# A change to a kernel

A Trainium2 kernel in raw Bass. Each change is traced through the code before it is run; then its result is given, and at the end why.

## The inputs

From the reference program:

~~~python
D_MODEL = 1024
BATCH = 1
SEQ = 256
DEPTH = 2
N_META = 16
D_ATTN = 512
D_REC = 512
D_MIX = D_ATTN + D_REC
ATTN_HEADS = 4
ATTN_HEAD_DIM = 64
V_HEAD_DIM = 2 * ATTN_HEAD_DIM
ROPE_DIM = ATTN_HEAD_DIM // 4
ROPE_THETA = 500000.0
REC_BLOCKS = 8
REC_BLOCK_DIM = D_REC // REC_BLOCKS
CONV_WIDTH = 4
LRU_C = 8.0
D_FF = -(-8 * D_MODEL // (3 * 256)) * 256
Q_BLOCK = 128
EPS = 1e-6
N_IN = 3 * D_ATTN + 2 * D_REC
GRID_W = 64
CTX_LEN = 256
NEG_INF = -1e30
MIX_WIDTH = D_MODEL
A_GROUPS = 4
A_CHUNK = 128
A_WIDTH = MIX_WIDTH // 2
A_GDIM = A_WIDTH // A_GROUPS
B_HEADS = 8
B_WIDTH = MIX_WIDTH - A_WIDTH
B_HDIM = B_WIDTH // B_HEADS
NA_ROWS = 8
NA_COLS = 16
NA_QCB = NA_COLS
NA_KCB = 2 * NA_COLS
C_HEADS = 16
C_KV_HEADS = 4
C_HDIM = D_MODEL // C_HEADS
C_QBLOCK = 128
ROPE_THETA_2 = 10000.0
D_FF_2 = 2816
CONV_W = 3
N_EVEN = (DEPTH + 1) // 2
N_ODD = DEPTH // 2
IN_AB = 2 * A_WIDTH + 3 * B_WIDTH
IN_C = (C_HEADS + 2 * C_KV_HEADS) * C_HDIM
_drawn_inputs = setup_inputs
def setup_inputs(seed=0):
    out = dict(first_inputs(seed))
    for name, value in second_inputs(seed + 1).items():
        if name != "x":
            out[name + "_2"] = value
    return out
def setup_inputs(seed=0):
    import zlib
    import numpy as np
    out = dict(_drawn_inputs(seed))
    spreads = {}
    factors = {'q_norm_g': 5.636,
     'k_norm_g': 4.985,
     'lambda_q2': 4.035,
     'subln_g': 3.866,
     'b_rg': 8.0,
     'b_ig': 8.0,
     'rec_norm_g': 3.589,
     'norm_ffn_g': 3.559,
     'a_b_s_2': 46.448,
     'a_v_g_2': 64.0,
     'b_rpb_2': 64.0,
     'c_q_g_2': 64.0,
     'c_k_g_2': 64.0,
     'conv_b_2': 52.867,
     'ctx_2': 3.201,
     'c_ctx_2': 3.305,
     'b_ada_2': 8.0,
     'norm_g_2': 6.278}
    for name, (base, spread) in spreads.items():
        noise = np.random.default_rng([zlib.crc32(name.encode()), seed]).standard_normal(out[name].shape)
        drawn = base * np.exp(spread * noise) if base else spread * noise
        out[name] = __import__('jax').numpy.asarray(drawn.astype(out[name].dtype))
    for name, factor in factors.items():
        out[name] = (out[name] * factor).astype(out[name].dtype)
    return out
~~~

## The kernel

This version passes the check below. Parts that the changes do not touch are left out, as marked.

~~~python
import math
from contextlib import ExitStack
import numpy as np
import concourse.bass as bass
from concourse import mybir
F32 = mybir.dt.float32
F32R = mybir.dt.float32r
ACT = mybir.ActivationFunctionType
ALU = mybir.AluOpType
AX_X = mybir.AxisListType.X
P = 128
D = 1024
KD = D // P
META = 16
SEQ = 256
CTX = 256
T1 = META + SEQ
T2 = SEQ + CTX
FF = 2816
# ... lines 20 to 25 stand in the diff
def rotation(half, width, dims):
    m = np.zeros((P, P), np.float32)
    for base in range(0, P, width):
        for d in range(half):
            m[base + half + d, base + d] = -1.0
# ... lines 31 to 42 left out
def rope_tables_second():
    t = np.arange(SEQ)
    inv = (np.float32(10000.0) ** (-np.arange(16, dtype=np.float32) / np.float32(16))).astype(np.float32)
    rows = (t // 64).astype(np.float32)[:, None] * inv
    cols = (t % 64).astype(np.float32)[:, None] * inv
# ... lines 48 to 51 left out
def constant_columns():
    ident = np.eye(P, dtype=np.float32)
    ones = np.ones((P, P), np.float32)
    bones = np.kron(np.eye(2, dtype=np.float32), np.ones((64, 64), np.float32))
    both = np.concatenate([ident, ones, bones], 1)
# ... lines 57 to 60 left out
    first = np.concatenate([c1, s1, causal, rotation(8, 64, 16)], 1)
# ... lines 62 to 64 left out
    c0 = np.clip(qc - 8, 0, 48)
# ... lines 66 to 88 left out
def program(nc, hT, ctxT, params, lamv, wgate, wsb, rpb, c_both, c_first, c_second,
            w_in1, w_out1, w_gu1, w_dn1, w_ada, w_in2, w_out2, w_qkv, w_outc, w_up2, w_dn2, out):
    ctx = ExitStack()
    with ctx:
        def sb(name, cols, dt=F32):
            return ctx.enter_context(nc.sbuf_tensor(name, [P, cols], dt))
        sems = {}
        def S(name):
            if name not in sems:
                sems[name] = ctx.enter_context(nc.semaphore(name))
            return sems[name]
        TH = T1 + CTX
# ... lines 101 to 104 left out
        WH_t = sb("WH_t", 2 * CH, F32R)
        WL_t = sb("WL_t", 2 * CH, F32R)
        Y = sb("Y", 4096)
        tmp = sb("tmp", 5200)
        cboth = sb("cboth", 384)
        cphase = sb("cphase", 2080)
        par = sb("par", NPARAM)
        small = sb("small", 64)
        ada = sb("ada", 2 * 96)
# ... lines 114 to 119 stand in the diff
        AL_t = sb("AL_t", FH * 512, F32R)
        PA = ctx.enter_context(nc.psum_tensor("PA", [P, 4, 512], F32))
        PB = ctx.enter_context(nc.psum_tensor("PB", [P, 4, 512], F32))
        def tiles(t, start, n, width):
            return t[:, start:start + n * width].rearrange("p (n w) -> p n w", w=width)
        H = tiles(H_t, 0, KD, TH)
# ... lines 126 to 133 stand in the diff
        ident, ones, bones = cboth[:, 0:128], cboth[:, 128:256], cboth[:, 256:384]
        adav = tiles(ada, 0, 48, 4)
        def pcol(name, i=0, n=1):
            c = PARAM[name][0] + i
            return par[:, c:c + n]
# ... lines 139 to 152 left out
        total = {}
        def take(key, n):
            base = total.get(key, 0)
            total[key] = base + n
# ... lines 157 to 178 stand in the diff
        H2 = H[:, :, META:TH]
        prj1 = tiles(big, 0, 20, T1)
        prj2 = tiles(big, 0, 20, 512)
        lins = []
        def linear(*a, **k):
            L = Linear(*a, **k)
            if lins:
                lins[-1].next = L
            lins.append(L)
            return L
        plan = []
        class Norm:
            def __init__(self, kind, l, T, src, groups, after):
                self.kind, self.l, self.T, self.src, self.groups, self.after = kind, l, T, src, groups, after
                n = KD * len(groups)
                self.q0 = take("n_sq", KD)
                self.r0 = take("n_rt", 1)
                self.x0 = take("n_xn", n if kind == "pre" else 0)
                self.xr0 = take("x_ready", n if kind == "pre" else 0)
# ... lines 198 to 228 stand in the diff
            else:
# ... lines 230 to 245 stand in the diff
        F0 = 1536 + 4 * T1
        glu_g = [tmp[:, F0 + j * T1:F0 + (j + 1) * T1] for j in range(2)]
        glu_p = [tmp[:, F0 + (2 + j) * T1:F0 + (3 + j) * T1] for j in range(2)]
        conv = [[tmp[:, F0 + (2 * j + x) * 512:F0 + (2 * j + x + 1) * 512] for x in range(2)] for j in range(2)]
        def tapv(l, t):
            return pcol(("fcw", l), t * 2 * FT, 2 * FT)
        def biasv(l):
            return pcol(("fcb", l), 0, 2 * FT)
# ... lines 254 to 294 left out
        raw_loaded = [S(f"raw_loaded{i}") for i in range(RAW)]
        raw_done = [S(f"raw_done{i}") for i in range(RAW)]
        def repeat(eng, n, step, body):
            groups = n // step
# ... lines 299 to 302 left out
            else:
                groups = 0
            for s in range(groups * step, n):
                body(0, s)
        def first(i, s, n):
            return isinstance(i, int) and s < n
        def before_norm(eng, idx):
# ... lines 310 to 313 left out
            if what == "linear":
                if prev.kind == "add":
                    eng.wait_ge(S("of_dve"), prev.d0 + prev.n * prev.outs)
                else:
                    eng.wait_ge(S("of_act"), prev.a0 + prev.n * prev.outs)
# ... lines 319 to 325 left out
        def _(sp):
            sp.dma_start(par[:, :], params).then_inc(S("par_loaded"), 16)
            sp.dma_start(tmp[:, 4096:4096 + LAM_COLS], lamv).then_inc(S("par_loaded"), 16)
            sp.dma_start(cboth[:, :], c_both).then_inc(S("cboth_loaded"), 16)
            sp.dma_start(H1, hT.rearrange("(k p) t -> p k t", p=P)).then_inc(S("hT_loaded"), 16)
            sp.dma_start(H2[:, :, SEQ:T2], ctxT.rearrange("(k p) t -> p k t", p=P)).then_inc(S("ctx_loaded"), 16)
            nf = c_first.shape[1]
            def load(i, s, L, which):
# ... lines 334 to 347 stand in the diff
                        for which in range(L.mul):
                            load(i, s, L, which)
                    repeat(sp, L.n, L.step, body)
                    if L is lins[0]:
                        sp.dma_start(cphase[:, 0:nf], c_first).then_inc(S("cfirst_loaded"), 16)
                        sp.dma_start(cphase[:, nf:nf + 1024], wgate).then_inc(S("cfirst_loaded"), 16)
            sp.wait_ge(S("post"), total["post"])
            sp.dma_start(out.rearrange("(k p) t -> p k t", p=P), H2[:, :, 0:SEQ]).then_inc(S("stored"), 16)
# ... lines 356 to 374 stand in the diff
                            elif L.kind in ("add", "conv"):
                                pe.wait_ge(S("of_dve"), L.d0 + o - 3 + i * (L.outs * L.step))
                            elif oo == 0:
                                pe.wait_ge(S("of_act"), L.a0 + s - 1 + i * L.step)
# ... lines 379 to 401 stand in the diff
                    pe.wait_ge(S("n_sq"), n.q0 + k + 1)
                    pe.matmul(PB[:, 0, 0:n.T], ones, sqb[k % 2][:, 0:n.T], start=(k == 0),
                              stop=(k == KD - 1)).then_inc(S("n_sum"), 1)
            def mix1_pe(pe, l):
                ps = [PB[:, :, 0:T1], PA[:, :, 0:T1]]
# ... lines 407 to 550 left out
            def mix3_pe(pe, xr0):
# ... lines 552 to 574 left out
                def scores(u):
# ... lines 576 to 578 left out
                    r = slice(64 * c, 64 * c + 64)
                    pe.matmul(PA[:, u % 2, :], prj2[r, j, b * 128:(b + 1) * 128], prj2[r, 8 + j // 4, :],
                              start=True, stop=True).then_inc(S("a3_s"), 1)
                def value(v, kb):
# ... lines 583 to 589 stand in the diff
                    linear_pe(x)
                elif what == "norm":
                    norm_pe(x)
                elif what == "mix1":
# ... lines 594 to 598 left out
        @block.vector
        def _(dve):
            count = [0]
            def link(ins):
# ... lines 603 to 663 stand in the diff
            def norm_dve(n):
                T = n.T
                dve.wait_ge(S("n_rt"), n.r0 + 1)
                link(dve.reciprocal(rt[:, 0:T], rt[:, 0:T]))
# ... lines 668 to 674 left out
                for j in range(len(items)):
                    k, g = items[j]
                    a, b = n.groups[g][:2]
                    if n.kind == "pre" and j >= 4:
                        dve.wait_ge(S("x_ready"), n.xr0 + j - 3)
# ... lines 680 to 693 left out
            def low(n, items, xnv, j):
                k, g = items[j]
                a, b, _, shift = n.groups[g]
                dve.wait_ge(S("n_hi"), n.x0 + j + 1)
                if shift is None:
                    dve.tensor_tensor(XL[:, k, a:b], xnv(j), XHf[:, k, a:b], ALU.subtract).then_inc(S("x_ready"), 1)
                else:
# ... lines 701 to 706 stand in the diff
                last = dve.tensor_tensor_reduce(sc[:, 0:64], tmp[:, a:a + 64], tmp[:, a + 64:a + 128], 1.0, 0.0,
                                                ALU.mult, ALU.add, lsum[:, j:j + 1])
                link(last)
            dve.tensor_scalar(cqg8, pcol("cqg"), 0.125, None, ALU.mult).then_inc(S("lam_dot"), 1)
# ... lines 711 to 724 left out
            link(dve.tensor_scalar(p, z2, 1.0 / 17, None, ALU.mult))
            for c in (15, 13, 11, 9, 7, 5, 3):
                link(dve.scalar_tensor_tensor(p, p, 1.0 / c, z2, ALU.add, ALU.mult))
            link(dve.scalar_tensor_tensor(p, p, 1.0, z, ALU.add, ALU.mult))
# ... lines 729 to 738 stand in the diff
                for l in range(2):
                    for v in range(2):
                        def m(what):
                            c = ((l * 2 + v) * 5 + what) * 8
# ... lines 743 to 751 left out
            def mix1_dve(l):
                groups = [prj1[:, 0:4, :], prj1[:, 4:8, :]]
                SQ, RT, TM = [sp1(0), sp1(1)], [sp1(2), sp1(3)], sp1(4)
                ps = [PB[:, :, 0:T1], PA[:, :, 0:T1]]
# ... lines 756 to 782 left out
                def combine(u):
# ... lines 784 to 792 left out
                    dve.scalar_tensor_tensor(m1_A[b][0:nq, 0:nk], m1_P[b][0:nq, 1, 0:nk], rr[b][0:nq, 1:2],
                                             m1_A[b][0:nq, 0:nk], ALU.mult, ALU.add).then_inc(S("at_a"), 1)
# ... lines 795 to 804 left out
                dve.tensor_tensor(XL[:, 0:4, 0:T1], OB, XHf[:, 0:4, 0:T1], ALU.subtract).then_inc(S("x_ready"), 1)
# ... lines 806 to 836 left out
                dve.tensor_tensor(XL[:, 4:8, 0:T1], U, XHf[:, 4:8, 0:T1], ALU.subtract).then_inc(S("x_ready"), 1)
            def mix2_dve(xr0):
# ... lines 839 to 845 left out
                dve.tensor_tensor(VA, VA, g_mu.unsqueeze(1).to_broadcast([P, 4, 512]), ALU.subtract).then_inc(S("g_vc"), 1)
# ... lines 847 to 852 left out
                def low2(g):
                    dve.wait_ge(S("g_hi"), g + 1)
                    dve.tensor_tensor(XL[:, g, :], g_s[g % 2], XHf[:, g, :], ALU.subtract).then_inc(S("x_ready"), 1)
                for g in range(4):
                    dve.wait_ge(S("g_m"), g + 1)
                    if g >= 2:
                        dve.wait_ge(S("x_ready"), xr0 + g - 1)
# ... lines 860 to 868 left out
            def attend(name, T0, U, width, xr0, place):
# ... lines 870 to 875 left out
                def norm(u):
# ... lines 877 to 881 left out
                def lowv(v):
                    k, row, col = place(v)
                    dve.wait_ge(S("a_hi"), T0 // 2 + v + 1)
                    dve.tensor_tensor(XL[row:row + 64, k, col:col + 256], PB[row:row + 64, v % 2, 0:256],
                                      XHf[row:row + 64, k, col:col + 256], ALU.subtract).then_inc(S("x_ready"), 1)
# ... lines 887 to 893 left out
            def mix3_dve(xr0):
                for g in range(3):
                    src, nt, T = m3_group(g)
                    SQ, RT, TM = m3_SQ(g), m3_RT(g), m3_TM(g)
                    ps = m3_ps(g)
# ... lines 899 to 924 left out
        @block.scalar
        def _(act):
            count = [0]
            def link(ins):
# ... lines 929 to 982 stand in the diff
            def norm_act(n, idx):
                T = n.T
                before_norm(act, idx)
                for k in range(KD):
                    if k >= 2:
                        act.wait_ge(S("n_sum"), n.q0 + k - 1)
                    act.activation(sqb[k % 2][:, 0:T], n.src[:, k, 0:T], ACT.Square).then_inc(S("n_sq"), 1)
                act.wait_ge(S("n_sum"), n.q0 + KD)
                act.activation(rt[:, 0:T], PB[:, 0, 0:T], ACT.Sqrt, bias=eps, scale=1.0 / D).then_inc(S("n_rt"), 1)
# ... lines 992 to 994 left out
                for k in range(KD):
                    for a, b, _, shift in n.groups:
                        act.wait_ge(S("n_xn"), n.x0 + j + 1)
                        x = xn4[j % 4][:, 0:b - a]
                        if shift is None:
                            ins = act.activation(XH[:, k, a:b], x, ACT.Copy)
                        else:
                            ins = act.activation(XH[:, k, a:b], x, ACT.Identity, bias=shiftc(n.l, shift, k))
# ... lines 1003 to 1016 stand in the diff
                SQ, RT = [sp1(0), sp1(1)], [sp1(2), sp1(3)]
                ps = [PB[:, :, 0:T1], PA[:, :, 0:T1]]
                for g in range(2):
                    act.activation(SQ[g], groups[g], ACT.Square).then_inc(S("qk_sq"), 1)
                act.wait_ge(S("qk_sum"), 2 * l + 1)
                act.activation(RT[0], ps[0], ACT.Sqrt, bias=eps, scale=1.0 / 64).then_inc(S("qk_rt"), 1)
                for t in range(3):
                    act.wait_ge(S("v_T"), 3 * l + t + 1)
                    act.activation(m1_V[:, t, :], PA[:, t, :], ACT.Copy).then_inc(S("v_ev"), 1)
                act.wait_ge(S("qk_sum"), 2 * l + 2)
                act.activation(RT[1], ps[1], ACT.Sqrt, bias=eps, scale=1.0 / 64).then_inc(S("qk_rt"), 1)
# ... lines 1028 to 1042 left out
                def evac_O(h):
                    act.wait_ge(S("at_o"), 4 * l + h + 1)
                    act.activation(sp1(1)[:, h, :], PB[:, 3, 0:T1], ACT.Copy).then_inc(S("at_oe"), 1)
# ... lines 1046 to 1056 left out
                act.activation(sp1(2), PA[:, :, 0:T1], ACT.Sqrt, bias=eps, scale=1.0 / 128).then_inc(S("o_rt"), 1)
                act.wait_ge(S("o_n"), l + 1)
                act.activation(XH[:, 0:4, 0:T1], sp1(1), ACT.Copy).then_inc(S("o_hi"), 1)
                XC, RG, IG = prj1[:, 0:4, :], prj1[:, 4:8, :], prj1[:, 8:12, :]
                XR, GA = prj1[:, 12:16, :], prj1[:, 16:20, :]
                for i in range(4):
                    ins = act.activation(XC[:, i, :], XR[:, i, :], ACT.Identity, bias=pcol(("cb", l), i),
                                         scale=pcol(("cw", l), 12 + i))
# ... lines 1065 to 1081 left out
                act.activation(sp1(1)[:, 0, :], PB[:, 0, 0:T1], ACT.Sqrt, bias=eps, scale=1.0 / 512).then_inc(S("lr_rt"), 1)
                act.wait_ge(S("lr_n"), l + 1)
                act.activation(XH[:, 4:8, 0:T1], sp1(4), ACT.Copy).then_inc(S("lr_hi"), 1)
# ... lines 1085 to 1161 left out
        def _(pool):
# ... lines 1163 to 1166 left out
            for r in range(4):
                for h in range(8):
                    q2, half = r // 2, r % 2
                    src = bass.AP(rpb.tensor, h * 465 + (7 - r) * 31 + 15 - 63, [[1, 64], [31, 4], [1, 64]])
                    dst = Y[half * 64:half * 64 + 64, (h * 2 + q2) * 256:(h * 2 + q2 + 1) * 256]
                    pool.dma_start(dst.rearrange("p (a b) -> p a b", a=4), src).then_inc(S("rpb_loaded"), 16)
def tiles_of(w, k0, kt, group):
    n = w.shape[1] // P
    t = w[k0 * P:(k0 + kt) * P].reshape(kt, P, n // group, group, P)
    return np.ascontiguousarray(t.transpose(2, 1, 3, 0, 4)).reshape(n // group, P, group * kt * P)
# ... lines 1177 to 1182 left out
def kernel(**inputs):
# ... lines 1184 to 1217 left out
    both, first_c, second_c = constant_columns()
    arrays = {
# ... lines 1220 to 1224 left out
        "wsb": np.concatenate([i["a_w_s_2"][0].transpose(2, 0, 1).reshape(P, 512),
                               np.broadcast_to(i["a_b_s_2"][0].reshape(1, 512), (P, 512))], 1),
        "rpb": i["b_rpb_2"][0],
        "c_both": both, "c_first": first_c, "c_second": second_c,
        "w_in1": np.stack([tiles_of(i["w_in"][l], 0, KD, 2) for l in range(2)]),
# ... lines 1230 to 1236 stand in the diff
        "w_outc": tiles_of(wo, 0, KD, 2),
        "w_up2": np.stack([tiles_of(pairs(i["w_up_2"][l]), 0, KD, 2) for l in range(2)]),
        "w_dn2": np.stack([down(i["w_down_2"][l]) for l in range(2)]),
    }
# ... lines 1241 to 1250 left out
~~~

## The check

Each version is built for the chip and then run in the instruction-level simulator with its race detector on. The run must end, and the outputs must be finite and agree with the reference within bounds. A version can fail by a data race, a semaphore race, a deadlock, NaN or inf, wrong values, a read of memory that it has not written, or a refusal by the build. The simulator fills memory that was never written with NaN and refuses most reads of bytes that still belong to an earlier tile.

## Change 1, to the kernel above

~~~diff
--- before.py
+++ after.py
@@ -20,6 +20,7 @@
 FT = FF // P
 FH = FT // 2
 EPS = 1e-6
+UNITS, UNIT = 4, KD * P
 RAW = 4
 CH = 2048
 BIG_MASK = -1e30
@@ -114,6 +115,7 @@
         mod = sb("mod", 2 * 2 * 40)
         sc = sb("sc", 64)
         cvec_t = sb("cvec_t", 16)
+        cpart_t = sb("cpart_t", 4 * KD, F32R)
         with nc.sbuf_tensor("big", [P, 2 * FH * 512], F32) as big:
             pass
         AH_t = sb("AH_t", FH * 512, F32R)
@@ -126,8 +128,7 @@
         XH, XL = tiles(XH_t, 0, KD, 512), tiles(XL_t, 0, KD, 512)
         XHf = tiles(XH_t.bitcast(F32), 0, KD, 512)
         RAWV = tiles(raw, 0, RAW, CH)
-        WH, WL = tiles(WH_t, 0, 2, CH), tiles(WL_t, 0, 2, CH)
-        WHf = tiles(WH_t.bitcast(F32), 0, 2, CH)
+        WHf = WH_t.bitcast(F32)
         AH, AL = tiles(AH_t, 0, FH, 512), tiles(AL_t, 0, FH, 512)
         AHf = tiles(AH_t.bitcast(F32), 0, FH, 512)
         YV = tiles(Y, 0, KD, 512)
@@ -157,22 +158,58 @@
             return base
         class Linear:
             def __init__(self, kind, src, n, T, rhs, ready, dst=None, tile0=0, kt=KD, ada_src=None,
-                         ada0=0, layer=0, lag=None):
+                         ada0=0, layer=0):
                 self.kind, self.src, self.n, self.T, self.rhs, self.ready = kind, src, n, T, rhs, ready
                 self.dst, self.tile0, self.kt, self.ada_src, self.ada0, self.layer = dst, tile0, kt, ada_src, ada0, layer
                 self.outs = 2 if kt == KD else 1
-                self.cols = self.outs * kt * P
+                self.cols = kt * P
                 self.mul = 2 if ada_src is not None else 1
                 self.step = RAW // self.mul
+                self.tps = self.outs + 2 * (self.mul - 1)
+                self.units = 1 if kt == KD else 2
+                self.lag = UNITS // (self.tps * self.units)
                 self.raw0 = take("raw", n * self.mul)
-                self.w0 = take("w", n)
-                self.o0 = take("out_ready", n * self.outs)
+                self.t0 = take("tile", n * self.tps)
+                self.u0 = take("unit", n * self.tps * self.units)
                 self.a0 = take("of_act", {"copy": n * self.outs, "glu": n}.get(kind, 0))
                 self.d0 = take("of_dve", {"add": n * self.outs, "glu": n, "conv": n * self.outs}.get(kind, 0))
                 self.h0 = take("hid", n if kind in ("glu", "conv") else 0)
                 self.c0 = take("conv", n if kind == "conv" else 0)
-                self.g0 = take("ada", n if ada_src is not None else 0)
                 self.next = None
+                self.flush = None
+            def chunk(self, s, q):
+                return self.raw0 + self.mul * s + q // 2, q % 2
+            def tile(self, i, s, q):
+                return self.t0 + self.tps * s + q + 1 + i * (self.step * self.tps)
+            def split(self, i, s, q):
+                r, part = self.chunk(s, q)
+                return 2 * (r // RAW) + (part + 1 if self.units == 1 else 2) + i * 2
+            def place(self, s, q):
+                return (self.u0 + (self.tps * s + q) * self.units) % UNITS * UNIT
+            def freed(self, i, s):
+                if not (isinstance(i, int) and s + self.lag >= self.n):
+                    return [[(self, i, s + self.lag, q)] for q in range(self.tps)]
+                if self.next is None:
+                    return [[]] * self.tps
+                queue = self.next.head()
+                free = 0
+                for t in range((self.n - self.lag) * self.tps, self.n * self.tps):
+                    free += self.units
+                    now = []
+                    while queue and free >= self.next.units:
+                        free -= self.next.units
+                        now.append((self.next, 0, *queue.pop(0)))
+                    if t == s * self.tps:
+                        rows = []
+                    if t >= s * self.tps:
+                        rows.append(now)
+                    if t == s * self.tps + self.tps - 1:
+                        return rows
+            def head(self):
+                return [(s, q) for s in range(self.lag) for q in range(self.tps)]
+            def group(self, s):
+                a = self.ada0 + s
+                return self.layer * 12 + a // 2, a % 2
         XV = (XH, XL)
         ACTV = (AH, AL)
         H1 = H[:, :, 0:T1]
@@ -198,31 +235,41 @@
                 self.p0 = take("post", 1 if kind == "post" else 0)
         def ffn(l, T, kind, w_up, w_dn, dst, ready, ada_src=None, layer=0):
             for hf in range(2):
-                up = linear(kind, w_up[l], FH, T, XV, ready, ada_src=ada_src, ada0=2 + FH * hf, layer=l,
+                up = linear(kind, w_up[l], FH, T, XV, ready, ada_src=ada_src, ada0=2 + FH * hf, layer=layer,
                             tile0=FH * hf)
                 plan.append(("linear", up))
                 down_kind = "add" if (kind == "glu" or hf == 1) else "copy"
-                dn = linear(down_kind, w_dn[l], KD, T, ACTV, ("hid", up.h0 + FH), dst=dst, kt=FH, tile0=KD * hf)
+                dn = linear(down_kind, w_dn[l], KD, T, ACTV, lambda k, h0=up.h0: ("hid", h0 + k + 1), dst=dst, kt=FH,
+                            tile0=KD * hf)
+                if ada_src is not None and hf == 1:
+                    dn.flush = layer * 12 + 11
                 plan.append(("linear", dn))
+        def tiles_ready(n):
+            return lambda k: ("x_ready", n.xr0 + (k + 1) * len(n.groups))
+        def all_ready():
+            v = total["x_ready"]
+            return lambda k: ("x_ready", v)
         for l in range(2):
             n = Norm("pre", l, T1, H1, [(0, T1, ("mixg", l), None)], None)
             plan.append(("norm", n))
-            rdy = ("x_ready", total["x_ready"])
-            plan.append(("linear", linear("copy", w_in1[l], 2, T1, XV, rdy, dst=prj1, ada_src=w_ada[l], ada0=0, layer=l)))
+            rdy = tiles_ready(n)
+            plan.append(("linear", linear("copy", w_in1[l], 2, T1, XV, rdy, dst=prj1)))
             plan.append(("linear", linear("copy", w_in1[l], 8, T1, XV, rdy, dst=prj1, tile0=4)))
             plan.append(("mix1", l))
             take("x_ready", 2)
-            plan.append(("linear", linear("add", w_out1[l], 4, T1, XV, ("x_ready", total["x_ready"]), dst=H1)))
+            plan.append(("linear", linear("add", w_out1[l], 2, T1, XV, all_ready(), dst=H1,
+                                          ada_src=w_ada[l], ada0=0, layer=l)))
+            plan.append(("linear", linear("add", w_out1[l], 2, T1, XV, all_ready(), dst=H1, tile0=4)))
             n = Norm("pre", l, T1, H1, [(0, T1, ("ffng", l), None)], None)
             plan.append(("norm", n))
-            ffn(l, T1, "glu", w_gu1, w_dn1, H1, ("x_ready", total["x_ready"]), ada_src=w_ada[l])
+            ffn(l, T1, "glu", w_gu1, w_dn1, H1, tiles_ready(n), ada_src=w_ada[l], layer=l)
         plan.append(("mods", 0))
         for l in range(2):
             both = [(0, SEQ, (l, 0, A_MIX), (0, 0)), (SEQ, T2, (l, 1, A_MIX), (0, 1))]
             T = T2 if l == 0 else SEQ
             n = Norm("pre", l, T2, H2, both, None)
             plan.append(("norm", n))
-            rdy = ("x_ready", total["x_ready"])
+            rdy = tiles_ready(n)
             if l == 0:
                 plan.append(("linear", linear("copy", w_in2, 10, T2, XV, rdy, dst=prj2)))
                 plan.append(("mix2", take("x_ready", 4 + 16)))
@@ -230,16 +277,21 @@
                 plan.append(("linear", linear("copy", w_qkv, 4, SEQ, XV, rdy, dst=prj2)))
                 plan.append(("linear", linear("copy", w_qkv, 2, T2, XV, rdy, dst=prj2, tile0=8)))
                 plan.append(("mix3", take("x_ready", 16)))
-            plan.append(("linear", linear("copy", w_out2 if l == 0 else w_outc, 4, T, XV,
-                                          ("x_ready", total["x_ready"]), dst=YV)))
+            plan.append(("linear", linear("copy", w_out2 if l == 0 else w_outc, 4, T, XV, all_ready(), dst=YV)))
             groups = [(0, SEQ, (l, 0, G_MIX), None), (SEQ, T2, (l, 1, G_MIX), None)][:T // SEQ]
             plan.append(("norm", Norm("post", l, T, YV, groups, None)))
             groups = [(0, SEQ, (l, 0, A_FFN), (24, 0)), (SEQ, T2, (l, 1, A_FFN), (24, 1))][:T // SEQ]
-            plan.append(("norm", Norm("pre", l, T, H2, groups, None)))
-            ffn(l, T, "conv", w_up2, w_dn2, YV, ("x_ready", total["x_ready"]), layer=l)
+            n = Norm("pre", l, T, H2, groups, None)
+            plan.append(("norm", n))
+            ffn(l, T, "conv", w_up2, w_dn2, YV, tiles_ready(n), layer=l)
             groups = [(0, SEQ, (l, 0, G_FFN), None), (SEQ, T2, (l, 1, G_FFN), None)][:T // SEQ]
             plan.append(("norm", Norm("post", l, T, YV, groups, None)))
         cvec = cvec_t.rearrange("p (k v) -> p k v", v=2)
+        cpart = cpart_t.rearrange("p (k v) -> p k v", v=4)
+        cpartf = cpart_t.bitcast(F32).rearrange("p (k v) -> p k v", v=4)
+        adag = tiles(ada, 0, 24, 8)
+        ada_rows = Y[0:4, 0:512]
+        fold = small[0:4, 38:40]
         sqb = [tmp[:, 0:512], tmp[:, 512:1024]]
         rt = tmp[:, 1024:1536]
         xn4 = [tmp[:, 1536 + j * T1:1536 + (j + 1) * T1] for j in range(4)]
@@ -334,14 +386,14 @@
                 r = L.raw0 + L.mul * s + which
                 slot = r % RAW
                 if not first(i, r, RAW):
-                    sp.wait_ge(raw_done[slot], r // RAW + i)
+                    sp.wait_ge(raw_done[slot], 2 * (r // RAW) + i * 2)
                 if which:
                     src = L.ada_src[L.ada0 + s + i * L.step]
                 elif L.kt == KD:
                     src = L.src[(L.tile0 if L.kind in ("glu", "conv") else L.tile0 // 2) + s + i * L.step]
                 else:
                     src = L.src[L.tile0 + s + i * L.step]
-                sp.dma_start(RAWV[:, slot, 0:(CH if which else L.cols)], src).then_inc(raw_loaded[slot], 16)
+                sp.dma_start(RAWV[:, slot, 0:(CH if which else L.outs * L.cols)], src).then_inc(raw_loaded[slot], 16)
             for idx, (what, L) in enumerate(plan):
                 if what == "linear":
                     def body(i, s, L=L):
@@ -356,19 +408,26 @@
             sp.wait_ge(S("stored"), 16)
         @block.tensor
         def _(pe):
+            def turn_ada(G, i):
+                pe.wait_ge(S("ada_row"), G + 1 + i)
+                if G:
+                    pe.wait_ge(S("ada_free"), G + i)
+                for t in range(4):
+                    mm = pe.matmul(PB[:, 2, 2 * t:2 * t + 2], ada_rows[:, t * P:(t + 1) * P], fold, start=True, stop=True)
+                mm.then_inc(S("ada_col"), 1)
             def linear_pe(L):
+                if L.flush is not None:
+                    turn_ada(L.flush, 0)
                 if L.a0:
                     pe.wait_ge(S("of_act"), L.a0)
                 if L.d0:
                     pe.wait_ge(S("of_dve"), L.d0)
-                pe.wait_ge(S(L.ready[0]), L.ready[1])
                 T, (hi, lo) = L.T, L.rhs
                 def body(i, s):
-                    r = L.raw0 + L.mul * s
-                    pe.wait_ge(raw_done[r % RAW], r // RAW + 1 + i)
-                    w = (L.w0 + s) % 2
                     for oo in range(L.outs):
                         o = L.outs * s + oo
+                        w = L.place(s, oo)
+                        pe.wait_ge(raw_done[L.chunk(s, oo)[0] % RAW], L.split(i, s, oo))
                         if not first(i, o, 4):
                             if L.kind == "copy":
                                 pe.wait_ge(S("of_act"), L.a0 + o - 3 + i * (L.outs * L.step))
@@ -379,23 +438,27 @@
                             else:
                                 pe.wait_ge(S("of_dve"), L.d0 + s - 1 + i * L.step)
                         for k in range(L.kt):
-                            c = (oo * L.kt + k) * P
-                            for m, (W, X) in enumerate(((WH, hi), (WH, lo), (WL, hi))):
-                                mm = pe.matmul(PA[:, o % 4, 0:T], W[:, w, c:c + P], X[:, k, 0:T],
+                            if s == 0 and oo == 0:
+                                name, value = L.ready(k)
+                                pe.wait_ge(S(name), value)
+                            c = w + k * P
+                            for m, (W, X) in enumerate(((WH_t, hi), (WH_t, lo), (WL_t, hi))):
+                                mm = pe.matmul(PA[:, o % 4, 0:T], W[:, c:c + P], X[:, k, 0:T],
                                                start=(k == 0 and m == 0), stop=(k == L.kt - 1 and m == 2))
                         mm.then_inc(S("out_ready"), 1)
                     if L.ada_src is not None:
-                        g = L.g0 + s
-                        r += 1
-                        pe.wait_ge(raw_loaded[r % RAW], 16 * (r // RAW + 1) + i * 16)
-                        if g >= 2:
-                            pe.wait_ge(S("ada_free"), g - 1 + i * L.step)
-                        for n in range(2):
-                            for k in range(KD):
-                                mm = pe.matmul(PB[:, 1 + g % 2, 2 * n:2 * n + 2],
-                                               RAWV[:, r % RAW, (n * KD + k) * P:(n * KD + k + 1) * P],
-                                               cvec[:, k, :], start=(k == 0), stop=(k == KD - 1))
-                        mm.then_inc(raw_done[r % RAW], 1)
+                        G, half = L.group(s)
+                        if half == 0 and G:
+                            turn_ada(G - 1, i)
+                        for q in (2, 3):
+                            w = L.place(s, q)
+                            pe.wait_ge(raw_done[L.chunk(s, q)[0] % RAW], L.split(i, s, q))
+                            for n in range(2):
+                                k = 4 * half + 2 * (q - 2) + n
+                                for m, W in enumerate((WH_t, WL_t)):
+                                    mm = pe.matmul(PB[0:4, 1, :], cpart[:, k, :], W[:, w + n * 512:w + (n + 1) * 512],
+                                                   start=(k == 0 and m == 0), stop=(k == KD - 1 and m == 1))
+                            mm.then_inc(S("out_ready"), 1)
                 repeat(pe, L.n, L.step, body)
             def norm_pe(n):
                 for k in range(KD):
@@ -583,7 +646,7 @@
                     g = (v // 2) // 4 * 2 + v % 2
                     return m3_V[:, kb, g * 64:(g + 1) * 64]
                 attend_pe(pe, 32, 32, scores, lambda u: range(4), value, lambda v: (0, v % 2 * 64, 0), xr0)
-            pe.wait_ge(S("cvec_ready"), 1)
+            pe.wait_ge(S("cvec_ready"), 2)
             pe.wait_ge(S("cboth_loaded"), 16)
             for what, x in plan:
                 if what == "linear":
@@ -603,61 +666,70 @@
                 count[0] += 1
                 ins.then_inc(S("dve_chain"), 1)
                 dve.wait_ge(S("dve_chain"), count[0])
-            def split_lo(L, i, s):
-                r, w = L.raw0 + L.mul * s, L.w0 + s
-                dve.wait_ge(S("w_hi"), w + 1 + i * L.step)
-                dve.tensor_tensor(WL[:, w % 2, 0:L.cols], RAWV[:, r % RAW, 0:L.cols], WHf[:, w % 2, 0:L.cols],
-                                  ALU.subtract).then_inc(raw_done[r % RAW], 1)
-            def evac(L, i, s):
+            def split_lo(L, i, s, q):
+                r, part = L.chunk(s, q)
+                w = L.place(s, q)
+                dve.wait_ge(S("w_hi"), L.tile(i, s, q))
+                dve.tensor_tensor(WL_t[:, w:w + L.cols], RAWV[:, r % RAW, part * UNIT:part * UNIT + L.cols],
+                                  WHf[:, w:w + L.cols], ALU.subtract).then_inc(raw_done[r % RAW], L.units)
+            def linear_dve(L):
                 T, st = L.T, L.step
-                if L.kind == "add":
-                    for oo in range(L.outs):
-                        o = L.outs * s + oo
-                        dve.wait_ge(S("out_ready"), L.o0 + o + 1 + i * (L.outs * st))
-                        k = (0 if L.kt == FH else L.tile0) + o + i * (L.outs * st)
-                        dve.tensor_tensor(L.dst[:, k, 0:T], L.dst[:, k, 0:T], PA[:, o % 4, 0:T],
-                                          ALU.add).then_inc(S("of_dve"), 1)
-                elif L.kind == "glu":
-                    dve.wait_ge(S("of_act"), L.a0 + s + 1 + i * st)
-                    dve.wait_ge(S("out_ready"), L.o0 + 2 * s + 2 + i * (2 * st))
-                    dve.tensor_tensor(glu_p[s % 2], glu_g[s % 2], PA[:, (2 * s + 1) % 4, 0:T],
-                                      ALU.mult).then_inc(S("of_dve"), 1)
+                def hidden_low(i, s, prod):
                     dve.wait_ge(S("hid_hi"), L.h0 + s + 1 + i * st)
                     k = s + i * st
-                    dve.tensor_tensor(AL[:, k, 0:T], glu_p[s % 2], AHf[:, k, 0:T],
-                                      ALU.subtract).then_inc(S("hid"), 1)
-                elif L.kind == "conv":
-                    def seg(ap):
-                        return ap.rearrange("p (g t) -> p g t", t=SEQ)
-                    def tap(o, t):
-                        return tapv(L.layer, t)[:, bass.ds(2 * L.tile0 + o + i * (2 * st), 1)]
-                    for x in range(2):
-                        o = 2 * s + x
-                        dve.wait_ge(S("conv_mid"), 2 * L.c0 + o + 1 + i * (2 * st))
-                        c, ps = seg(conv[s % 2][x][:, 0:T]), seg(PA[:, o % 4, 0:T])
-                        dve.scalar_tensor_tensor(c[:, :, 1:SEQ], ps[:, :, 0:SEQ - 1], tap(o, 0), c[:, :, 1:SEQ],
-                                                 ALU.mult, ALU.add).then_inc(S("conv_left"), 1)
-                    for x in range(2):
-                        o = 2 * s + x
-                        dve.wait_ge(S("conv_left"), 2 * L.c0 + o + 1 + i * (2 * st))
-                        c, ps = seg(conv[s % 2][x][:, 0:T]), seg(PA[:, o % 4, 0:T])
-                        dve.scalar_tensor_tensor(c[:, :, 0:SEQ - 1], ps[:, :, 1:SEQ], tap(o, 2), c[:, :, 0:SEQ - 1],
-                                                 ALU.mult, ALU.add).then_inc(S("of_dve"), 1)
-                    dve.wait_ge(S("conv_silu"), L.c0 + s + 1 + i * st)
-                    a, g = (conv[s % 2][x][:, 0:T] for x in range(2))
-                    dve.tensor_tensor(a, a, g, ALU.mult).then_inc(S("conv_prod"), 1)
-                    dve.wait_ge(S("hid_hi"), L.h0 + s + 1 + i * st)
-                    k = s + i * st
-                    dve.tensor_tensor(AL[:, k, 0:T], a, AHf[:, k, 0:T], ALU.subtract).then_inc(S("hid"), 1)
-            def linear_dve(L):
+                    dve.tensor_tensor(AL[:, k, 0:T], prod, AHf[:, k, 0:T], ALU.subtract).then_inc(S("hid"), 1)
                 def body(i, s):
-                    if isinstance(i, int) and s + 2 >= L.n:
-                        if L.next:
-                            split_lo(L.next, 0, s + 2 - L.n)
-                    else:
-                        split_lo(L, i, s + 2)
-                    evac(L, i, s)
-                m = max(L.n - 2, 0)
+                    todo = L.freed(i, s)
+                    def splits(q):
+                        for x in todo[q]:
+                            split_lo(*x)
+                    if L.kind == "add":
+                        for q in range(L.outs):
+                            dve.wait_ge(S("out_ready"), L.tile(i, s, q))
+                            o = L.outs * s + q
+                            k = (0 if L.kt == FH else L.tile0) + o + i * (L.outs * st)
+                            dve.tensor_tensor(L.dst[:, k, 0:T], L.dst[:, k, 0:T], PA[:, o % 4, 0:T],
+                                              ALU.add).then_inc(S("of_dve"), 1)
+                            splits(q)
+                    elif L.kind == "copy":
+                        for q in range(L.outs):
+                            splits(q)
+                    elif L.kind == "glu":
+                        splits(0)
+                        dve.wait_ge(S("of_act"), L.a0 + s + 1 + i * st)
+                        dve.wait_ge(S("out_ready"), L.tile(i, s, 1))
+                        dve.tensor_tensor(glu_p[s % 2], glu_g[s % 2], PA[:, (2 * s + 1) % 4, 0:T],
+                                          ALU.mult).then_inc(S("of_dve"), 1)
+                        for q in range(1, L.tps):
+                            splits(q)
+                        hidden_low(i, s, glu_p[s % 2])
+                    elif L.kind == "conv":
+                        def seg(ap):
+                            return ap.rearrange("p (g t) -> p g t", t=SEQ)
+                        def tap(o, t):
+                            return tapv(L.layer, t)[:, bass.ds(2 * L.tile0 + o + i * (2 * st), 1)]
+                        for x in range(2):
+                            o = 2 * s + x
+                            dve.wait_ge(S("conv_mid"), 2 * L.c0 + o + 1 + i * (2 * st))
+                            c, ps = seg(conv[s % 2][x][:, 0:T]), seg(PA[:, o % 4, 0:T])
+                            dve.scalar_tensor_tensor(c[:, :, 1:SEQ], ps[:, :, 0:SEQ - 1], tap(o, 0), c[:, :, 1:SEQ],
+                                                     ALU.mult, ALU.add).then_inc(S("conv_left"), 1)
+                        for x in range(2):
+                            o = 2 * s + x
+                            dve.wait_ge(S("conv_left"), 2 * L.c0 + o + 1 + i * (2 * st))
+                            c, ps = seg(conv[s % 2][x][:, 0:T]), seg(PA[:, o % 4, 0:T])
+                            dve.scalar_tensor_tensor(c[:, :, 0:SEQ - 1], ps[:, :, 1:SEQ], tap(o, 2), c[:, :, 0:SEQ - 1],
+                                                     ALU.mult, ALU.add).then_inc(S("of_dve"), 1)
+                        splits(0)
+                        dve.wait_ge(S("conv_silu"), L.c0 + s + 1 + i * st)
+                        a, g = (conv[s % 2][x][:, 0:T] for x in range(2))
+                        dve.tensor_tensor(a, a, g, ALU.mult).then_inc(S("conv_prod"), 1)
+                        splits(1)
+                        hidden_low(i, s, a)
+                    if L.kind != "glu":
+                        for q in range(L.outs, L.tps):
+                            splits(q)
+                m = max(L.n - L.lag, 0)
                 repeat(dve, m, L.step, body)
                 for s in range(m, L.n):
                     body(0, s)
@@ -701,6 +773,10 @@
                     dve.scalar_tensor_tensor(XL[:, k, a:b], xnv(j), shiftc(n.l, shift, k), XHf[:, k, a:b],
                                              ALU.add, ALU.subtract).then_inc(S("x_ready"), 1)
             dve.memset(small[:, 0:1], EPS).then_inc(S("eps_ready"), 1)
+            dve.wait_ge(S("cvec_hi"), 1)
+            dve.tensor_tensor(cpart[:, :, 2:4], cvec, cpartf[:, :, 0:2], ALU.subtract).then_inc(S("cvec_ready"), 1)
+            dve.wait_ge(S("cboth_loaded"), 16)
+            dve.tensor_tensor(fold, ident[0:4, 0:2], ident[0:4, 2:4], ALU.add).then_inc(S("cvec_ready"), 1)
             dve.wait_ge(S("par_loaded"), 32)
             for j in range(4):
                 a = 4096 + j * 128
@@ -729,10 +805,10 @@
             link(dve.tensor_scalar(z2, pcol("lru", 0, 8), 0.0, 8.0, ALU.min, ALU.mult))
             link(dve.scalar_tensor_tensor(nls, p, -16.0, z2, ALU.mult, ALU.add))
             dve.tensor_scalar(pls, nls, -1.0, None, ALU.mult).then_inc(S("nls_ready"), 1)
-            split_lo(lins[0], 0, 0)
-            split_lo(lins[0], 0, 1)
+            for s, q in lins[0].head():
+                split_lo(lins[0], 0, s, q)
             def mods_dve():
-                dve.wait_ge(S("ada_free"), 48)
+                dve.wait_ge(S("ada_free"), 24)
                 for l in range(2):
                     for v in range(2):
                         link(dve.tensor_tensor(av(l, v, 0, 48), av(l, v, 0, 48), pcol(("bada", l), 0, 48), ALU.add))
@@ -929,54 +1005,74 @@
                 count[0] += 1
                 ins.then_inc(S("act_chain"), 1)
                 act.wait_ge(S("act_chain"), count[0])
-            def split_hi(L, i, s):
-                r, w = L.raw0 + L.mul * s, L.w0 + s
+            def split_hi(L, i, s, q):
+                r, part = L.chunk(s, q)
+                w = L.place(s, q)
                 act.wait_ge(raw_loaded[r % RAW], 16 * (r // RAW + 1) + i * 16)
-                act.activation(WH[:, w % 2, 0:L.cols], RAWV[:, r % RAW, 0:L.cols], ACT.Copy).then_inc(S("w_hi"), 1)
-            def evac(L, i, s):
+                act.activation(WH_t[:, w:w + L.cols], RAWV[:, r % RAW, part * UNIT:part * UNIT + L.cols],
+                               ACT.Copy).then_inc(S("w_hi"), 1)
+            def ada_columns(G, i):
+                act.wait_ge(S("ada_col"), G + 1 + i)
+                act.activation(adag[:, G + i, :], PB[:, 2, 0:8], ACT.Copy).then_inc(S("ada_free"), 1)
+            def linear_act(L):
                 T, st = L.T, L.step
-                if L.kind == "copy":
-                    for oo in range(L.outs):
-                        o = L.outs * s + oo
-                        act.wait_ge(S("out_ready"), L.o0 + o + 1 + i * (L.outs * st))
-                        k = (0 if L.kt == FH else L.tile0) + o + i * (L.outs * st)
-                        act.activation(L.dst[:, k, 0:T], PA[:, o % 4, 0:T], ACT.Copy).then_inc(S("of_act"), 1)
-                elif L.kind == "glu":
-                    act.wait_ge(S("out_ready"), L.o0 + 2 * s + 1 + i * (2 * st))
-                    act.activation(glu_g[s % 2], PA[:, (2 * s) % 4, 0:T], ACT.Silu).then_inc(S("of_act"), 1)
-                    act.wait_ge(S("of_dve"), L.d0 + s + 1 + i * st)
-                    act.activation(AH[:, s + i * st, 0:T], glu_p[s % 2], ACT.Copy).then_inc(S("hid_hi"), 1)
-                elif L.kind == "conv":
-                    if not first(i, s, 2) or L.tile0:
-                        act.wait_ge(S("hid"), L.h0 + s - 1 + i * st)
-                    for x in range(2):
-                        o = 2 * s + x
-                        act.wait_ge(S("out_ready"), L.o0 + o + 1 + i * (2 * st))
-                        c = 2 * L.tile0 + o + i * (2 * st)
-                        act.activation(conv[s % 2][x][:, 0:T], PA[:, o % 4, 0:T], ACT.Identity,
-                                       bias=biasv(L.layer)[:, bass.ds(c, 1)],
-                                       scale=tapv(L.layer, 1)[:, bass.ds(c, 1)]).then_inc(S("conv_mid"), 1)
-                    act.wait_ge(S("of_dve"), L.d0 + 2 * s + 2 + i * (2 * st))
-                    g = conv[s % 2][1][:, 0:T]
-                    act.activation(g, g, ACT.Silu).then_inc(S("conv_silu"), 1)
-                    act.wait_ge(S("conv_prod"), L.c0 + s + 1 + i * st)
-                    act.activation(AH[:, s + i * st, 0:T], conv[s % 2][0][:, 0:T], ACT.Copy).then_inc(S("hid_hi"), 1)
-                if L.ada_src is not None:
-                    r = L.raw0 + 2 * s + 1
-                    g = L.g0 + s
-                    act.wait_ge(raw_done[r % RAW], r // RAW + 1 + i)
-                    act.activation(adav[:, L.layer * 24 + L.ada0 + s + i * st, :], PB[:, 1 + g % 2, 0:4],
-                                   ACT.Copy).then_inc(S("ada_free"), 1)
-            def linear_act(L):
+                def hidden_high(i, s, prod):
+                    act.activation(AH[:, s + i * st, 0:T], prod, ACT.Copy).then_inc(S("hid_hi"), 1)
                 def body(i, s):
-                    act.wait_ge(S("out_ready"), L.o0 + L.outs * (s + 1) + i * (L.outs * L.step))
-                    if isinstance(i, int) and s + 2 >= L.n:
-                        if L.next:
-                            split_hi(L.next, 0, s + 2 - L.n)
-                    else:
-                        split_hi(L, i, s + 2)
-                    evac(L, i, s)
-                m = max(L.n - 2, 0)
+                    todo = L.freed(i, s)
+                    def done(q):
+                        act.wait_ge(S("out_ready"), L.tile(i, s, q))
+                    def splits(q):
+                        for x in todo[q]:
+                            split_hi(*x)
+                    if L.kind in ("copy", "add"):
+                        for q in range(L.outs):
+                            done(q)
+                            if L.kind == "copy":
+                                o = L.outs * s + q
+                                k = (0 if L.kt == FH else L.tile0) + o + i * (L.outs * st)
+                                act.activation(L.dst[:, k, 0:T], PA[:, o % 4, 0:T], ACT.Copy).then_inc(S("of_act"), 1)
+                            splits(q)
+                    elif L.kind == "glu":
+                        done(0)
+                        if not first(i, s, 2) or L.tile0:
+                            act.wait_ge(S("of_dve"), L.d0 + s - 1 + i * st)
+                        act.activation(glu_g[s % 2], PA[:, (2 * s) % 4, 0:T], ACT.Silu).then_inc(S("of_act"), 1)
+                        splits(0)
+                        done(1)
+                        splits(1)
+                    elif L.kind == "conv":
+                        if not first(i, s, 2) or L.tile0:
+                            act.wait_ge(S("hid"), L.h0 + s - 1 + i * st)
+                        for x in range(2):
+                            o = 2 * s + x
+                            done(x)
+                            c = 2 * L.tile0 + o + i * (2 * st)
+                            act.activation(conv[s % 2][x][:, 0:T], PA[:, o % 4, 0:T], ACT.Identity,
+                                           bias=biasv(L.layer)[:, bass.ds(c, 1)],
+                                           scale=tapv(L.layer, 1)[:, bass.ds(c, 1)]).then_inc(S("conv_mid"), 1)
+                        splits(0)
+                        act.wait_ge(S("of_dve"), L.d0 + 2 * s + 2 + i * (2 * st))
+                        g = conv[s % 2][1][:, 0:T]
+                        act.activation(g, g, ACT.Silu).then_inc(S("conv_silu"), 1)
+                        splits(1)
+                        act.wait_ge(S("conv_prod"), L.c0 + s + 1 + i * st)
+                        hidden_high(i, s, conv[s % 2][0][:, 0:T])
+                    if L.ada_src is not None:
+                        G, half = L.group(s)
+                        if half == 0 and G:
+                            ada_columns(G - 1, i)
+                        for q in (L.outs, L.outs + 1):
+                            done(q)
+                            splits(q)
+                        if half == 1:
+                            act.activation(ada_rows, PB[0:4, 1, :], ACT.Copy).then_inc(S("ada_row"), 1)
+                    if L.kind == "glu":
+                        act.wait_ge(S("of_dve"), L.d0 + s + 1 + i * st)
+                        hidden_high(i, s, glu_p[s % 2])
+                if L.flush is not None:
+                    ada_columns(L.flush, 0)
+                m = max(L.n - L.lag, 0)
                 repeat(act, m, L.step, body)
                 for s in range(m, L.n):
                     body(0, s)
@@ -1003,14 +1099,16 @@
                         ins.then_inc(S("n_hi"), 1)
                         j += 1
             act.wait_ge(S("par_loaded"), 32)
-            act.activation(cvec_t[:, :], pcol("cvec", 0, 16), ACT.Silu).then_inc(S("cvec_ready"), 1)
+            act.activation(cvec_t[:, :], pcol("cvec", 0, 16), ACT.Silu).then_inc(S("cvec_silu"), 1)
+            act.wait_ge(S("cvec_silu"), 1)
+            act.activation(cpart[:, :, 0:2], cvec, ACT.Copy).then_inc(S("cvec_hi"), 1)
             act.wait_ge(S("lam_dot"), 1)
             act.activation(lsum, lsum, ACT.Exp).then_inc(S("lam_exp"), 1)
             link(act.activation(sc[:, 0:8], pcol("lru", 0, 8), ACT.Abs))
             act.activation(sc[:, 0:8], sc[:, 0:8], ACT.Exp, scale=-1.0).then_inc(S("lru_exp"), 1)
             act.wait_ge(S("eps_ready"), 1)
-            split_hi(lins[0], 0, 0)
-            split_hi(lins[0], 0, 1)
+            for s, q in lins[0].head():
+                split_hi(lins[0], 0, s, q)
             def mix1_act(l, before):
                 act.wait_ge(S("of_act"), before.a0 + before.n * before.outs)
                 groups = [prj1[:, 0:4, :], prj1[:, 4:8, :]]
@@ -1230,7 +1328,7 @@
         "w_out1": np.stack([tiles_of(i["w_out"][l], 0, KD, 2) for l in range(2)]),
         "w_gu1": np.stack([tiles_of(pairs(i["w_gu"][l]), 0, KD, 2) for l in range(2)]),
         "w_dn1": np.stack([down(i["w_down"][l]) for l in range(2)]),
-        "w_ada": np.stack([tiles_of(i["w_ada_2"][l], 0, KD, 2) for l in range(2)]),
+        "w_ada": i["w_ada_2"].reshape(2, 2, 4, P, 12, 512).transpose(0, 4, 1, 3, 2, 5).reshape(2, 24, P, CH),
         "w_in2": tiles_of(i["w_in_ab_2"][0], 0, KD, 2),
         "w_out2": tiles_of(i["w_out_ab_2"][0], 0, KD, 2),
         "w_qkv": tiles_of(wq, 0, KD, 2),
~~~

### Trace

1. The hunks in order.
   - Constants `UNITS, UNIT = 4, 1024`.
   - New `cpart_t` (32 columns of F32R).
   - `WH_t`/`WL_t` become four 1024-column units.
   - `Linear` gains `tps`, `units`, `lag`, counters `tile` and `unit`, and `chunk/tile/split/place/freed/head/group/flush`.
   - The plan moves the early ada work into `w_out1`, makes `ready` per k, and sets `dn.flush`.
   - New views `adag`, `ada_rows` (`Y[0:4, 0:512]`) and `fold` (`small[0:4, 38:40]`).
   - SP: `raw_done` counts 2 per use.
   - PE: `turn_ada` (PB bank 2), ada rows into PB bank 1, semaphores `ada_row`, `ada_col`, `ada_free`.
   - DVE and ACT: splits per tile, new evacuation order, `cpart` and `fold` setup, `mods_dve` waits for `ada_free` 24.
   - Host: new `w_ada` layout.

2. Do the unit slots fit? With kt=8 and mul=1, `tps` is 2, `units` 1, `lag` 2. With mul=2, `tps` is 4 and `lag` 1. With kt=11, `tps` is 1, `units` 2, `lag` 2 and `cols` 1408. Every `n*tps*units` is even, so `u0` is even and a two-unit tile starts at column 0 or 2048; 2048+1408 = 3456 is below 4096. One loop turn advances 8 units in every kind, so the slot is the same for every `i`. The slots fit.

3. Do raw chunks and counts agree? For mul=2, q=0,1 lie in chunk r and q=2,3 in chunk r+1. `split_lo` adds 1 per half, or 2 for a kt=11 tile, so each slot use adds 2. SP waits `2 * (r // RAW) + i * 2`, and PE waits `2*(r//RAW)+part+1`, or +2. All increments now come from DVE in queue order. The counts agree.

4. Can a weight unit be overwritten early? ACT runs `done(q)` and then `splits(q)`, which writes the tile `lag` steps later in the same unit. DVE writes WL only after `w_hi`, itself after that `done`. At a change of linear, take glu with n=11 followed by kt=11: s=10 covers t=40..43, and one two-unit tile is released after t=41 and one after t=43. From kt=11 to kt=8, each freed tile releases two. Tile order is the same on PE, ACT and DVE, so `w_hi` and `out_ready` both follow `tile`. Closed by `act.wait_ge(S("out_ready"), L.tile(i, s, q))`.

5. Is there a cycle in glu? PE tile (s,2) needs splits made at s-1. ACT makes them after `done(2)` of s-1, and DVE runs `splits` before `hidden_low`. ACT's `hidden_high` waits for `of_dve` of s, which DVE increments after `of_act` and tile 1. Neither awaits a later tile. No cycle appears.

6. Ada arithmetic. Host: input rows become (half, 4, P), columns (12, 512); a = 2g+half selects the block. PE uses k = 4*half + 2*(q-2) + n with column `w + n*512`, which matches. `cpart` has 4 columns, hi v0, v1 and lo v0, v1; the output `PB[0:4, 1, :]` is 512 fp32, one bank. `fold` has rows [1,0],[0,1],[1,0],[0,1], so it adds the hi and lo rows. `adag[G]` column 2t+v lies at flat 8G+2t+v, tile 4g+t of a layer's 96 columns. The values are right. Group 6 is split between hf=0 s=10 (a=12) and hf=1 s=0 (a=13); the down linear between uses only PA, so bank 1 keeps the partial sum.

7. Setup. ACT fills `cvec`, then `cpart` hi after `cvec_silu`; DVE waits `cvec_hi`, writes lo, then `fold` after `cboth_loaded`; PE waits `cvec_ready` 2. All written before the first read.

8. How often is each group turned? PE: `if half == 0 and G: turn_ada(G - 1, i)`; also `if L.flush is not None: turn_ada(L.flush, 0)`. The counts assume one turn per group: `turn_ada` waits `ada_free` ≥ G+i and ACT waits `ada_col` ≥ G+1+i.
   - Layer 0, `w_out1`: a=0, G=0, no turn. a=1 finishes group 0, `ada_row` = 1.
   - Layer 0, ffn hf=0, s=0: a=2, G=1, half 0, turn 0, `ada_col` = 1. s=2: a=4, turn 1.
   - hf=1: s=0 is a=13, half 1. s=1 is a=14, G=7, turn 6. s=9 is a=22, G=11, turn 10, `ada_col` = 11. s=10 finishes group 11, `ada_row` = 12.
   - Down linear hf=1, `dn.flush = layer * 12 + 11` = 11: turn 11, `ada_col` = 12; ACT copies it, `ada_free` = 12.
   - Layer 1, `w_out1` with `ada0=0, layer=l`, s=0: `group` returns 12, half 0. G is 12, hence true, so `turn_ada(11, 0)` runs a second time.

9. What does the second turn of group 11 do? PE: `ada_row` ≥ 12 and `ada_free` ≥ 11 are already met, so after tiles q=0,1 it writes `PB[:, 2, 0:8]` and makes `ada_col` 13. ACT: after `done(0)`, `splits(0)`, `done(1)`, `splits(1)` it calls `ada_columns(11, 0)`. Its wait `ada_col` ≥ 12 was met by the flush a layer earlier. It therefore reads `PB[:, 2, 0:8]` ordered only after `out_ready` of tile 1, which precedes the four turn matmuls.

10. Does another edge order that pair? Between tile 1 and the turn, PE has only the two satisfied waits. ACT's `splits(0)` and `splits(1)` depend on `raw_loaded` and tiles 0 and 1, not on the turn. The next PE increment of `out_ready` (tile q=2) comes after the turn, but ACT awaits it only after `ada_columns`. So nothing orders PE's write against ACT's read of bank 2. The Trainium skill's PSUM page says that a TensorE write and a ScalarE read of one bank and quadrant at once raise a collision, and that bank use must be semaphore-guarded.

11. Does it heal later? No: from here the counts are one ahead. `turn_ada(12)` in ffn waits `ada_free` ≥ 12, already met by the flush's copy, and ACT for group 12 waits `ada_col` ≥ 13, already met by the duplicate. The read of group 12's columns is again unordered with its write, and so on to group 23. `mods_dve` waits for 24 while 25 copies occur, so the last can run beside DVE's in-place additions to `ada`.

12. Is `ada_rows` in `Y` safe? The pool block DMAs the bias table over all of `Y`; its four preceding lines are left out, so what orders those DMAs is not visible. No finding rests on it.

13. Weighing. Slots, splits, host layout and ada arithmetic hold. The duplicate turn of group 11 is certain on every run: both calls are unrolled Python decisions. Likely timing (ACT still splitting while the matmuls finish) would often give correct bytes, so wrong values are less likely to be met first than the detector's report of PE's write against ACT's read of PB bank 2. The stale `ada_col` count is its cause. The forecast is a data race on PB bank 2 in layer 1's `w_out1`.

Verdict before the run: it fails with a data race (chance of passing: 5 in 100).

### Result

The version failed with a data race.

~~~text
PsumBankConflict: PSUM bank conflict (core 0): Activation READ(PB) and the earlier PE WRITE(PB) both use PSUM bank 6, partitions 0-31, and nothing orders them: the earlier instruction is PE instruction #3276 and engine Activation is only synchronized with PE instructions through #3272.
Prior Instruction I-3289 :  PE Matmult out=[dt.float32@PB_set+1030:[[2048, 128], [1, 2]]] in=[dt.float32@small_set+38:[[64, 4], [1, 2]], dt.float32@Y_set+384:[[4096, 4], [1, 128]]] start_tensor_calc=True stop_tensor_calc=True tile_size=(32, 128) tile_position=(0, 0)  update:S[ada_col]++1
Current Instruction I-13110 : ACT Activation wait:S[ada_col]>=12 out=[dt.float32@ada_set+88:[[192, 128], [1, 8]]] in=[dt.float32@PB_set+1024:[[2048, 128], [1, 8]], 0, 1, 0] func=ActivationFunctionType.Copy  update:S[ada_free]++1
~~~

## Trying a fix

Steps 8 to 10 found it. PB+1024 is bank 2 of PB, the message's bank 6. ACT I-13110 writes ada_set+88, the columns of group 11, waiting for ada_col>=12, which the flush already supplied; PE I-3289 is the second turn's matmul. Skipping that turn and its copy keeps the needed flush before mix1.

~~~diff
--- before.py
+++ after.py
@@ -449,5 +449,5 @@
                     if L.ada_src is not None:
                         G, half = L.group(s)
-                        if half == 0 and G:
+                        if half == 0 and G % 12:
                             turn_ada(G - 1, i)
                         for q in (2, 3):
@@ -1061,5 +1061,5 @@
                     if L.ada_src is not None:
                         G, half = L.group(s)
-                        if half == 0 and G:
+                        if half == 0 and G % 12:
                             ada_columns(G - 1, i)
                         for q in (L.outs, L.outs + 1):
~~~

With `G % 12`, groups 0 to 10 and 12 to 22 turn in the body, 11 and 23 in the flush: 24 turns, 24 copies, matching `mods_dve`. ACT's copy of group 11's rows out of bank 1 stays ordered before PE's write there at G=12 because the flush waited for `ada_row` 12. The open risk is `ada_rows` in `Y`: if the pool's left-out waits release the bias-table DMAs during layer 1, a second race shows. That risk is sizeable, so a pass is only somewhat likely. Chance of passing: 66 in 100.

The patched version passed the check.

The run confirms that with each group turned once the checker finds no race. It does not show the chip's behaviour, as the patched version was not run on a chip, and neither hunk was tested alone. The patch cures the fault: the duplicate turn and its copy are gone, the flush stays, and no overlap or part of the change is given up. The forecast's `Y` risk was a guess at left-out lines.

## Why change 1 failed

A wait for a count that an earlier increment has already met does not order a later write. This rule comes from the code and the message. Before the change the counts could not run ahead: every ada block had its own number from `take("ada", n)`, ACT waited for that block's own `raw_done` count, and blocks alternated between two banks.

A chip could be harmed if the two accesses overlap in time. The PSUM page calls a TensorE write beside a ScalarE read of one bank and quadrant a hardware error with wrong data. From the duplicate turn on, the count stays one ahead, so ACT may also copy columns that PE has not yet written. At the duplicate itself these can be what `mix1`, which also uses all four banks of PB, left in bank 2 (not run).

The trace in hindsight. Steps 8 to 10 decided it. The message bears them out and puts ACT's synchronization at #3272, four instructions before the last turn matmul, #3276. One clause is false, the end of step 11: the last copy cannot run beside DVE's additions to `ada`. ACT makes that copy at the start of layer 1's last down linear, ahead of the `split_hi` calls whose `w_hi` DVE awaits in that linear before `mods_dve`. Step 11's 25 copies recount: 24 groups plus one duplicate; the patched version makes 24. Step 12 left open what it could not see; the patched version's pass shows only that this checker raised no objection there. Step 13's remark that the bytes would often be right is a guess, not run.

To carry over. When work is indexed by a number that runs on across layers, and a separate flush closes each layer, count the turns of the last group at the layer boundary: a test for "not the very first group" also fires at the next layer's start and leaves absolute semaphore counts one ahead.
